# A change to a kernel

A Trainium2 kernel in raw Bass. Each change is traced through the code before it is run; then its result is given, and at the end why.

## The inputs

From the reference program:

~~~python
D_MODEL = 1024
BATCH = 1
SEQ = 256
DEPTH = 2
GDN_HEADS = D_MODEL // 256
GDN_DK = 128
GDN_DV = 128
GDN_CONV = 4
GDN_CHUNK = 64
MOBA_HEADS = D_MODEL // 128
MOBA_DH = 64
MOBA_BLOCK = 256
MOBA_TOPK = 3
MOBA_QCHUNK = 32
ROPE_DIMS = MOBA_DH // 4
ROPE_THETA = 500000.0
GDN_QK_W = GDN_HEADS * GDN_DK
GDN_V_W = GDN_HEADS * GDN_DV
MOBA_W = MOBA_HEADS * MOBA_DH
D_MIX = GDN_V_W + MOBA_W
IN_SPLITS = (GDN_QK_W, GDN_QK_W, GDN_V_W, GDN_HEADS, GDN_HEADS, GDN_V_W, MOBA_W, MOBA_W, MOBA_W)
N_IN = sum(IN_SPLITS)
D_FF = 256 * ((8 * D_MODEL // 3 + 255) // 256)
FFN_CONV = 3
DEEPNORM_ALPHA = (2 * DEPTH) ** 0.25
DEEPNORM_BETA = (8 * DEPTH) ** -0.25
LN_EPS = 1e-5
NORM_EPS = 1e-6
GRID_W = 64
CTX_LEN = 256
N_MIXERS = 2
RET_HEADS = 4
RET_QK_DIM = D_MODEL // RET_HEADS
RET_V_DIM = 2 * D_MODEL // RET_HEADS
RET_CHUNK = 128
NAT_HEAD_DIM = 32
NAT_HEADS = D_MODEL // NAT_HEAD_DIM
NAT_WIN_ROWS = 8
NAT_WIN_COLS = 16
MLP_HIDDEN = 4 * D_MODEL
ROPE_BASE = 10000.0
def setup_inputs(seed=0):
    out = dict(first_inputs(seed))
    for name, value in second_inputs(seed + 1).items():
        if name != "x":
            out[name + "_2"] = value
    return out
def setup_inputs(seed=0):
    import zlib
    import numpy as np
    out = dict(_drawn_inputs(seed))
    spreads = {}
    factors = {'gdn_norm_g': 8.0, 'ffn_conv_b': 8.0, 'ada_b_2': 3.209, 'nat_rpb_2': 64.0}
    for name, (base, spread) in spreads.items():
        noise = np.random.default_rng([zlib.crc32(name.encode()), seed]).standard_normal(out[name].shape)
        drawn = base * np.exp(spread * noise) if base else spread * noise
        out[name] = jnp.asarray(drawn.astype(out[name].dtype))
    for name, factor in factors.items():
        out[name] = (out[name] * factor).astype(out[name].dtype)
    return out
~~~

## The kernel

This version passes the check below. Parts that the changes do not touch are left out, as marked.

~~~python
from contextlib import ExitStack, contextmanager
import concourse.bass as bass
from concourse import mybir
F32 = mybir.dt.float32
F32R = mybir.dt.float32r
ALU = mybir.AluOpType
ACT = mybir.ActivationFunctionType
AX_X = mybir.AxisListType.X
P = 128
D = 1024
KT = D // P
SEQ = 256
# ... lines 13 to 16 left out
HG, CHUNK = 4, 64
# ... lines 18 to 24 left out
NH, ND = 32, 32
GRID_W = 64
# ... lines 27 to 32 left out
C_HALF = C_SIN + NT * 8
C_NAT = C_HALF + 2
C_MISC = C_NAT + GRID_W
C_FOLD = C_MISC + 2
C_REV = C_FOLD + 24
C_SEL = C_REV + P
C_END = C_SEL + 39
# ... lines 40 to 126 left out
        self.name, self.eng = name, eng
# ... lines 128 to 135 left out
    def gives(self, sem, by=1):
        self.made[sem] = self.made.get(sem, 0) + by
        return by
    def takes(self, sem, by=1):
        self.used[sem] = self.used.get(sem, 0) + by
        return self._value("used", self.used, sem)
    def beyond(self, sem, ahead):
        return self._value("used", self.used, sem) + ahead
    def given(self, sem):
        return self._value("made", self.made, sem)
# ... lines 146 to 150 left out
        before = {f"{kind} {sem}": v for kind, counts in kinds for sem, v in counts.items()}
# ... lines 152 to 162 left out
def build(nc, a, out):
    with ExitStack() as ctx:
        held = {}
        def on(name):
            if name not in held:
                held[name] = ctx.enter_context(nc.semaphore(name))
            return held[name]
# ... lines 170 to 172 left out
        cst = sb("cst", [C_END])
# ... lines 174 to 230 left out
        xf1 = sbb("xf1", [NT, KT, P])
# ... lines 232 to 239 left out
        npr = st_("npr", [3, 4, 2 * SEQ])
        npt0 = st_("npt", [4, 4, P])
        pt.close()
        zt_hi = s2("zt_hi", [KT, 2 * SEQ], F32R)
        zt_lo = s2("zt_lo", [KT, 2 * SEQ], F32R)
# ... lines 245 to 267 left out
        xf2 = sm("xf2", [2, KT, P])
# ... lines 269 to 271 left out
        gate_b = sm("gate_b", [2, D])
        pm2.close()
        pc.close()
        pn = ExitStack()
        sn = tensors(pn)
        nv = sn("nv", [2 * NT, D])
# ... lines 278 to 285 stand in the diff
        nb_win = nb[:, SEQ:].rearrange("p (b h s c) -> p b h s c", b=2, h=4, s=6)
        pn.close()
        two.close()
        ps = [ctx.enter_context(nc.psum_tensor(f"ps{i}", [P, 512], F32)) for i in range(8)]
        V, A, G, T = nc.vector, nc.scalar, nc.gpsimd, nc.tensor
        ident = cst[:, C_ID:C_ID + P]
        ones = cst[:, C_ONE:C_ONE + P]
        def heads(ap, n):
            return ap.rearrange("p (h c) -> p h c", h=n)
        def per_head(ap, width):
            return ap.unsqueeze(2).to_broadcast([P, ap.shape[1], width])
        def over_heads(ap, n):
            return ap.unsqueeze(1).to_broadcast([P, n, ap.shape[1]])
        def fetch(sp, halves):
# ... lines 300 to 302 left out
            for n, src in enumerate(halves):
                dst = raw[:, s, n * 1024:(n + 1) * 1024].rearrange("p (k c) -> p k c", k=src.shape[1])
                sp.eng.dma_start(dst, src).then_inc(on(f"raw_full{s}"), sp.gives(f"raw_full{s}", 16))
        def fetch_ada(sp, l):
            for n in range(ADA_UNITS):
# ... lines 308 to 314 left out
                for half, src in enumerate(rows_unit(a["ada_w_2"][l], 4 * (n % 2), 512 * (n // 2))):
                    dst = raw[:, s, half * 1024:(half + 1) * 1024].rearrange("p (k c) -> p k c", k=2)
                    sp.eng.dma_start(dst, src).then_inc(on(f"ada_full{u % RAW_SLOTS}"), 16)
        def after_ada(sp, l, n):
            sp.eng.wait_ge(on("ada_used"), ADA_UNITS * (l + 1) - RAW_SLOTS + n)
        def cols_unit(w, c0, c1):
            v = w.rearrange("(k p) n -> p k n", p=P)
            return [v[:, :, bass.ds(c, P)] for c in (c0, c1)]
        def rows_unit(w, k0, c0, n_k=4, width=512):
            v = w.rearrange("(k p) n -> p k n", p=P)
            h = n_k // 2
            return [v[:, bass.ds(k0 + h * j, h), bass.ds(c0, width)] for j in range(2)]
# ... lines 327 to 362 left out
        def up_unit(pe, outs, x_hi, x_lo, sem, toks=(slice(None), slice(None))):
# ... lines 364 to 372 left out
        def rows_product(pe, outs, x_hi, x_lo, ks, first_k, last_k, sem, n_k=4, width=512, behind_first=None):
# ... lines 374 to 404 left out
        def pe_fold(pe):
            for f in range(4):
                ins = T.matmul(ps[3][:, 24 * f:24 * f + 24], ada_row[:, hs(f)], cst[:, C_FOLD:C_FOLD + 24],
# ... lines 408 to 410 left out
        PROJ_BANK = (2, 0, 4, 2)
# ... lines 412 to 430 left out
        def hs(h):
            return slice(h * P, (h + 1) * P)
        def pe_start(pe):
            pe.eng.wait_ge(on("warm"), pe.takes("warm"))
            pe_warm(3)
            pe.eng.wait_ge(on("ident_in"), pe.takes("ident_in", 16))
            for t in range(NT):
# ... lines 438 to 444 stand in the diff
                T.matmul(ps[6][:, :], a_mat[:, 0, 0:P], a_mat[:, 0, :], start=True, stop=True)
        def pe_params(pe):
            pe.eng.wait_ge(on("rows_in"), pe.takes("rows_in", 16 * 8))
            for n in range(3):
                ins = T.transpose(ps[6][:, hs(n)], rows[:, n, :], ident)
            ins.then_inc(on("par_ps"), pe.gives("par_ps"))
        def pe_params2(pe):
            pe.eng.wait_ge(on("rows2_in"), pe.takes("rows2_in", 80))
            for n in range(2):
                ins = T.transpose(ps[7][:, hs(n)], rows2[:, n, :], ident)
# ... lines 455 to 509 left out
        def pe_step(pe, step):
# ... lines 511 to 594 left out
            elif name == "ws":
                t, lo = n // 2, CHUNK * (n % 2)
                half, tok = slice(lo, lo + CHUNK), slice(n * CHUNK, (n + 1) * CHUNK)
# ... lines 598 to 604 left out
            elif name == "ov":
                t, lo = n // 2, CHUNK * (n % 2)
                half = slice(lo, lo + CHUNK)
# ... lines 608 to 661 left out
        def pe_norm(pe, src, bank=4, fold=False):
# ... lines 663 to 665 left out
            for t in range(NT):
# ... lines 667 to 673 left out
                ins.then_inc(on("xnt_ps"), pe.gives("xnt_ps"))
# ... lines 675 to 736 left out
        def pool_start(pool):
            G.memset(rows[:, :, :], 0.0).then_inc(on("p_step"), pool.gives("p_step"))
            G.memset(rows2[:, :, :], 0.0).then_inc(on("p_step"), pool.gives("p_step"))
            G.memset(cs[:, :, :], 0.0).then_inc(on("cs_zero"), pool.gives("cs_zero"))
            G.memset(lay[:, :], 0.0).then_inc(on("p_step"), pool.gives("p_step"))
# ... lines 742 to 755 left out
        def pool_params(pool, l):
# ... lines 757 to 761 left out
            def load(dst, src, sem="rows_in"):
                e.dma_start(dst, src).then_inc(on(sem), pool.gives(sem, 16))
# ... lines 764 to 781 left out
        def pool_mixer(pool, l):
            if l:
                pool.eng.wait_ge(on("xT"), pool.takes("xT", 2 * NT))
            G.memset(state[:, :], 0.0).then_inc(on("state0"), pool.gives("state0"))
            for step in [*EARLY, *mixer_steps()]:
                name, n = step if isinstance(step, tuple) else (step, 0)
                if name == "ss":
                    pool.eng.wait_ge(on("pow_in"), pool.takes("pow_in"))
                    G.tensor_tensor(gp[:, 64:80], gp[:, 64:80],
                                             cst[:, C_MISC:C_MISC + 1].to_broadcast([P, 16]), ALU.pow).then_inc(
                                                 on("pow_out"), pool.gives("pow_out"))
                elif name == "kv":
                    pool.eng.wait_ge(on("gate_x"), pool.takes("gate_x"))
                    for t in range(NT):
                        pool.eng.wait_ge(on("kv_out"), pool.takes("kv_out"))
                        for dst, at in ((k_bg, 112), (k_dec, 120)):
                            ins = G.tensor_tensor(heads(dst[:, t, :], HG), heads(k_tok[:, t, :], HG),
                                                  per_head(gp[:, at + 4 * t:at + 4 * t + 4], P), ALU.mult)
# ... lines 800 to 809 left out
                elif name == "ob":
                    pool.eng.wait_ge(on("pow_in"), pool.takes("pow_in"))
                    at = 176 + 4 * n
                    G.tensor_tensor(gp[:, at:at + 4], gp[:, at:at + 4],
                                             cst[:, C_MISC:C_MISC + 1].to_broadcast([P, 4]), ALU.pow).then_inc(
                                                 on("pow_out"), pool.gives("pow_out"))
        def pool_level(pool, n, t):
            lev = cst[:, C_LEV + n * P:C_LEV + (n + 1) * P]
            G.tensor_tensor(heads(m_lev[n % 2][:, t, :], HG), heads(att2[:, 0, t, :], HG),
                                     over_heads(lev, HG), ALU.mult).then_inc(on("m_lev"), pool.gives("m_lev"))
        def pool_norm(pool):
            for t in range(NT):
                pool.eng.wait_ge(on("pow_in"), pool.takes("pow_in"))
                c = 32 * t + 16
                G.tensor_tensor(small[:, c:c + 1], small[:, c:c + 1],
                                         cst[:, C_MISC:C_MISC + 1], ALU.pow).then_inc(
                                             on("pow_out"), pool.gives("pow_out"))
        def act_copy(dst, src):
            return A.activation(dst, src, ACT.Copy)
        def act_start(act):
# ... lines 830 to 839 stand in the diff
            act.eng.wait_ge(on("par2_ps"), act.takes("par2_ps"))
            act_copy(par2[:, :, :], ps[7][:, 0:2 * P]).then_inc(on("par2"), act.gives("par2"))
            act.eng.wait_ge(on("par2"), act.given("par2"))
            act.eng.wait_ge(on("cs_zero"), act.takes("cs_zero"))
            A.activation(cs[:, :, 22:24], par2[:, 0, 64:80].rearrange("p (n k) -> p k n", n=2), ACT.Silu).then_inc(
                on("cs_in"), act.gives("cs_in"))
        def act_mixer(act, l):
            act.eng.wait_ge(on("par_ps"), act.takes("par_ps"))
            act_copy(par[:, :, :], ps[6][:, 0:3 * P]).then_inc(on("par"), act.gives("par"))
# ... lines 849 to 866 left out
            for n in range(4):
                split_hi(act)
                act.eng.wait_ge(on("proj_ps"), act.takes("proj_ps"))
                for t in range(NT):
                    src = ps[PROJ_BANK[n] + t][:, :]
                    if n == 0:
                        ins = A.activation(silu_z[:, t, :], src, ACT.Silu)
                    elif n == 3:
                        ins = act_copy(v_tok[:, t, :], src)
                    else:
                        ins = act_copy(qk_tok[:, t, HM * (n - 1):HM * n, :], heads(src, HM))
# ... lines 878 to 881 left out
            for step in mixer_steps():
                if step == ("out", 0):
                    act.eng.wait_ge(on("ada_used"), ADA_UNITS * (l + 1))
                    act_copy(ada_row, ps[5][:, :]).then_inc(on("ada_row"), act.gives("ada_row"))
# ... lines 886 to 890 left out
        def act_step(act, step):
            name, n = step if isinstance(step, tuple) else (step, 0)
            if name == "ss":
                act.eng.wait_ge(on("sums_ps"), act.takes("sums_ps"))
                act_copy(sums_row, ps[7][:, 64:64 + SEQ]).then_inc(on("sums_row"), act.gives("sums_row"))
# ... lines 896 to 917 left out
            elif name == "kn":
                for t in range(NT):
                    act.eng.wait_ge(on("rule_ps"), act.takes("rule_ps"))
                    act_copy(kn[:, :, t * P:(t + 1) * P], heads(ps[2 + t][:, :], HG)).then_inc(
                        on("kn"), act.gives("kn"))
            elif name == "turn":
                for t in range(NT):
                    act.eng.wait_ge(on("rule_ps"), act.takes("rule_ps"))
                    act_copy(att2[:, 0, t, :], ps[t][:, :]).then_inc(on("turn_A"), act.gives("turn_A"))
                    act_copy(att2[:, 1, t, :], ps[2 + t][:, :]).then_inc(on("turn_q"), act.gives("turn_q"))
            elif name == "y":
                for t in range(NT):
                    act.eng.wait_ge(on("yy_ps"), act.takes("yy_ps"))
                    act_copy(dec_y[:, t, :], ps[2 + t][:, :]).then_inc(on("yy"), act.gives("yy"))
            elif name == "uw":
                for t in range(NT):
                    act.eng.wait_ge(on("rule_ps"), act.takes("rule_ps"))
                    act_copy(d_inc[:, t, :], ps[2 + t][:, :]).then_inc(on("a_step"), act.gives("a_step"))
                    act_copy(w_t[:, :, t * P:(t + 1) * P], heads(ps[t][:, :], HG)).then_inc(
                        on("uw"), act.gives("uw"))
            elif name == "out":
                act.eng.wait_ge(on("rule_ps"), act.takes("rule_ps"))
                act_copy(xt_hi[:, 0:HG, n * P:(n + 1) * P], heads(ps[n][:, :], HG)).then_inc(
# ... lines 941 to 954 left out
            elif name == "mb":
                for b in range(2):
                    act.eng.wait_ge(on("att_ps"), act.takes("att_ps"))
                    act_copy(pm_t[:, b, :], ps[6 + b][:, 0:3 * P]).then_inc(on("prob_t"), act.gives("prob_t"))
            elif name == "mc":
                for b in range(2):
                    r = slice(DH * b, DH * b + DH)
                    act.eng.wait_ge(on("att_ps"), act.takes("att_ps"))
                    act_copy(xt_hi[r, 4 + n, :], ps[6 + b][r, 0:2 * P]).then_inc(on("a_hi"), act.gives("a_hi"))
        def act_norm(act, hi, bank=4, mods=None):
            for t in range(NT):
                act.eng.wait_ge(on("xnt_ps"), act.takes("xnt_ps"))
                for g in range(2):
                    src = heads(ps[bank + 2 * t + g][:, :], 4)
                    if mods:
# ... lines 970 to 975 left out
                        src = fine[:, t, 4 * g:4 * g + 4, :]
                    act_copy(hi[:, 4 * g:4 * g + 4, t * P:(t + 1) * P], src).then_inc(
                        on("x_hi"), act.gives("x_hi"))
        def act_context(act, t):
            act.eng.wait_ge(on("xnt_ps"), act.takes("xnt_ps"))
            for k in range(KT):
                A.activation(xf1[:, t, k, :], ps[4 + 2 * t + k // 4][:, hs(k % 4)], ACT.Identity,
# ... lines 983 to 985 left out
            act_copy(zt_hi[:, :, t * P:(t + 1) * P], xf1[:, t, :, :]).then_inc(on("c_hi"), act.gives("c_hi"))
        def act_ffn(act, l):
            def up(j, f):
                act.eng.wait_ge(on("up_ps"), act.takes("up_ps"))
                b = ps[4 + j % 4]
                for g in range(2):
                    A.activation(hid[:, j % 4, g, :], b[:, g * SEQ:(g + 1) * SEQ], ACT.Identity,
                                 scale=par[:, 1, bass.ds(f + FT * g, 1)],
                                 bias=par[:, 1, bass.ds(f + 44 + FT * g, 1)]).then_inc(
# ... lines 995 to 1001 left out
            def up_end(j, f):
                act.eng.wait_ge(on("gated"), act.takes("gated"))
                act_copy(h_hi[:, bass.ds(f, 1), :], hid[:, j % 4, 1:2, :]).then_inc(on("h_hi"), act.gives("h_hi"))
# ... lines 1005 to 1015 left out
                        act_gates(act, (0, 1))
                    if n in (5, 7):
                        act_context(act, (n - 5) // 2)
        def dve_start(dve):
# ... lines 1020 to 1028 stand in the diff
            for _ in range(SPLIT_SLOTS):
                split_lo(dve)
        def taps(dve, dst, src, weights):
            for d, w in enumerate(weights, 1):
                V.scalar_tensor_tensor(dst[:, d:SEQ], src[:, 0:SEQ - d], w, dst[:, d:SEQ], ALU.mult, ALU.add).then_inc(
                    on("v_step"), dve.gives("v_step"))
                dve.eng.wait_ge(on("v_step"), dve.given("v_step"))
        def dve_mixer(dve, l):
            dve.eng.wait_ge(on("par"), dve.takes("par"))
            for u in range(6):
                b = ps[4 + u % 3] if u % 3 < 2 else ps[0]
                dve.eng.wait_ge(on("tap"), dve.takes("tap", 2))
                for g in range(2):
                    f = 2 * u + g
                    dst, src = qkv[:, f, :], b[:, g * SEQ:(g + 1) * SEQ]
                    w = [par[:, 2, 12 * j + f:12 * j + f + 1] for j in (2, 1, 0)]
                    taps(dve, dst, src, w if g == 0 else w[:2])
                V.scalar_tensor_tensor(dst[:, 3:SEQ], src[:, 0:SEQ - 3], w[2], dst[:, 3:SEQ],
                                               ALU.mult, ALU.add).then_inc(on("conv"), dve.gives("conv"))
# ... lines 1048 to 1064 left out
        def dve_step(dve, step):
# ... lines 1066 to 1069 left out
            if name == "ss":
                dve.eng.wait_ge(on("ss_ps"), dve.takes("ss_ps"))
                tsc(two_by(gp[:, 64:80]), two_by(ps[7][:, 320:352])[:, :, 8:16], NORM_EPS, None, ALU.add).then_inc(
                    on("pow_in"), dve.gives("pow_in"))
            elif name == "gate":
                V.tensor_copy(two_by(gp[:, 0:16]), two_by(ps[7][:, 320:352])[:, :, 0:8]).then_inc(on("v_step"), dve.gives("v_step"))
                dve.eng.wait_ge(on("v_step"), dve.given("v_step"))
                tt(two_by(gp[:, 32:40]), two_by(gp[:, 0:16])[:, :, 0:4], over_heads(lay[:, 4:8], NT), ALU.add).then_inc(
# ... lines 1078 to 1083 left out
                V.scalar_tensor_tensor(x, x, 0.0, gp[:, 56:64], ALU.max, ALU.add).then_inc(
# ... lines 1085 to 1088 left out
                tsc(gp[:, 24:32], gp[:, 24:32], 1.0, None, ALU.add).then_inc(on("v_step"), dve.gives("v_step"))
                dve.eng.wait_ge(on("v_step"), dve.given("v_step"))
                V.reciprocal(gp[:, 24:32], gp[:, 24:32]).then_inc(on("v_step"), dve.gives("v_step"))
# ... lines 1092 to 1103 left out
            elif name == "gsum":
# ... lines 1105 to 1107 left out
                tt(gp[:, 120:128], gp[:, 96:104], gp[:, 88:96], ALU.subtract).then_inc(
# ... lines 1109 to 1116 left out
                for t in range(NT):
                    dve.eng.wait_ge(on("grow_ps"), dve.takes("grow_ps"))
                    tt(heads(dec_y[:, t, :], HG), heads(ps[t][:, :], HG),
                                per_head(gp[:, 88 + 4 * t:92 + 4 * t], P), ALU.subtract).then_inc(
# ... lines 1121 to 1124 left out
                for t in range(NT):
                    dve.eng.wait_ge(on("gate_act"), dve.takes("gate_act"))
                    d = heads(dec_y[:, t, :], HG)
                    tt(heads(d_inc[:, t, :], HG), d, over_heads(cst[:, C_INC:C_INC + P], HG), ALU.mult).then_inc(
                        on("v_step"), dve.gives("v_step"))
                    tt(heads(d_beta[:, t, :], HG), d, over_heads(cst[:, C_STR:C_STR + P], HG), ALU.mult).then_inc(
                        on("v_step"), dve.gives("v_step"))
                    dve.eng.wait_ge(on("v_step"), dve.given("v_step"))
                    tt(heads(d_beta[:, t, :], HG), heads(d_beta[:, t, :], HG),
                               per_head(gp[:, 24 + 4 * t:28 + 4 * t], P), ALU.mult).then_inc(
                                   on("v_step"), dve.gives("v_step"))
            elif name == "kv":
                for t in range(NT):
                    dve.eng.wait_ge(on("kv_ps"), dve.takes("kv_ps"))
                    tt(heads(k_tok[:, t, :], HG), heads(ps[2 + t][:, :], HG),
                               per_head(gp[:, 68 + 8 * t:72 + 8 * t], P), ALU.mult).then_inc(
                                   on("v_step"), dve.gives("v_step"))
                    tt(heads(v_beta[:, t, :], HG), heads(ps[4 + 2 * t][:, :], HG),
                               per_head(gp[:, 24 + 4 * t:28 + 4 * t], P), ALU.mult).then_inc(
# ... lines 1144 to 1152 left out
            elif name == "turn":
                dve.eng.wait_ge(on("v_step"), dve.given("v_step"))
                for t in range(NT):
                    id4 = over_heads(ident, HG)
                    xi, xti = heads(x_inv[:, t, :], HG), heads(xt_inv[:, t, :], HG)
                    tt(xi, heads(a_mat[:, t, :], HG), over_heads(cst[:, C_M1:C_M1 + P], HG), ALU.mult).then_inc(
                        on("v_step"), dve.gives("v_step"))
                    dve.eng.wait_ge(on("v_step"), dve.given("v_step"))
                    tt(xi, id4, xi, ALU.subtract).then_inc(on("v_step"), dve.gives("v_step"))
                    dve.eng.wait_ge(on("turn_A"), dve.takes("turn_A"))
                    tt(heads(m_lev[1][:, t, :], HG), heads(att2[:, 0, t, :], HG),
                       over_heads(cst[:, C_LEV + P:C_LEV + 2 * P], HG), ALU.mult).then_inc(
                           on("m_lev"), dve.gives("m_lev"))
                    tt(xti, heads(att2[:, 0, t, :], HG), over_heads(cst[:, C_LEV:C_LEV + P], HG), ALU.mult).then_inc(
                        on("v_step"), dve.gives("v_step"))
                    dve.eng.wait_ge(on("v_step"), dve.given("v_step"))
                    tt(xti, id4, xti, ALU.subtract).then_inc(on("x_inv"), dve.gives("x_inv"))
            elif name == "x":
                dve.eng.wait_ge(on("x_inv"), dve.given("x_inv"))
                dve.eng.wait_ge(on("v_step"), dve.given("v_step"))
                for t in range(NT):
                    dve.eng.wait_ge(on("xx_ps"), dve.takes("xx_ps"))
                    if n < 5:
                        tt(x_inv[:, t, :], x_inv[:, t, :], ps[t][:, :], ALU.subtract).then_inc(
                            on("v_step"), dve.gives("v_step"))
                    tt(xt_inv[:, t, :], xt_inv[:, t, :], ps[2 + t][:, :], ALU.subtract).then_inc(
                        on("x_inv"), dve.gives("x_inv"))
            elif name == "ws":
                t, lo = n // 2, CHUNK * (n % 2)
                half = slice(lo, lo + CHUNK)
# ... lines 1183 to 1185 left out
                tt(a_mat[half, t, :], d_inc[half, t, :], ps[4][half, :], ALU.subtract).then_inc(
                    on("v_new"), dve.gives("v_new"))
            elif name == "ov":
                t, c = n // 2, 144 + 4 * n
                dve.eng.wait_ge(on("os_ps"), dve.takes("os_ps"))
                if n < N_CHUNKS - 1:
# ... lines 1192 to 1195 left out
                    tt(heads(state[:, :], HG), heads(state[:, :], HG), per_head(gp[:, c:c + 4], P), ALU.mult).then_inc(
# ... lines 1197 to 1199 left out
                    tt(state[:, :], state[:, :], ps[4][:, :], ALU.add).then_inc(on("state"), dve.gives("state"))
# ... lines 1201 to 1289 left out
        def dve_norm(dve, halves, n, hi, lo, fine=None, behind_sums=None):
# ... lines 1291 to 1319 left out
            for t in range(NT):
                for g in range(2):
                    dve.eng.wait_ge(on("x_hi"), dve.takes("x_hi"))
                    x = (slice(None), slice(4 * g, 4 * g + 4), slice(t * P, (t + 1) * P))
                    src = fine[:, t, 4 * g:4 * g + 4, :] if fine is not None else heads(ps[4 - bank + 2 * t + g][:, :], 4)
# ... lines 1325 to 1328 left out
        def dve_ffn(dve):
            def up(j, f):
                b = ps[4 + j % 4]
                dve.eng.wait_ge(on("tap_f"), dve.takes("tap_f", 2))
                for d in (1, 2):
                    for g in range(2):
                        dst, src = hid[:, j % 4, g, :], b[:, g * SEQ:(g + 1) * SEQ]
# ... lines 1336 to 1365 left out
        def dve_coef(dve, n, gain, bias, l, chunk, stream, sem="v_step"):
# ... lines 1367 to 1399 left out
        def pe_turned(pe, src, banks, ends_unit=False):
# ... lines 1401 to 1441 left out
        def half(c):
# ... lines 1443 to 1458 left out
                V.tensor_tensor(yt, yt, gate, ALU.mult).then_inc(on("v_step"), dve.gives("v_step"))
                dve.eng.wait_ge(on("v_step"), dve.given("v_step"))
            else:
                sem = "v_step" if form == "fresh" else "y_add"
# ... lines 1463 to 1465 left out
                V.tensor_tensor(x, x, yt, ALU.add).then_inc(on("v_step"), dve.gives("v_step"))
# ... lines 1467 to 1588 left out
        ALL, LAT = (0, 1, 2, 3), (2, 3)
# ... lines 1590 to 1739 left out
        def dve_head(dve, h, last_head):
# ... lines 1741 to 1793 left out
            if last_head:
                dve.eng.wait_ge(on("y_add"), dve.given("y_add"))
                dve.eng.wait_ge(on("xc_in"), dve.takes("xc_in", 16))
                dve.eng.wait_ge(on("gate_b"), dve.takes("gate_b", 4))
# ... lines 1798 to 1811 left out
            tsc(r_stat[:, :, 8:9], r_stat[:, :, 7:8], LN_EPS, None, ALU.add).then_inc(
# ... lines 1813 to 1815 left out
            for t in ALL:
                c = 12 * t
                tsc(rv[:, t, :], ps[4 + t][:, :], rsm[:, c + 6:c + 7], rsm[:, c + 8:c + 9],
                            ALU.subtract, ALU.mult).then_inc(on("v_step"), dve.gives("v_step"))
# ... lines 1820 to 1824 left out
            for t in ALL:
                dve.eng.wait_ge(on("rt_hi"), dve.takes("rt_hi"))
                x = slice(t * P, (t + 1) * P)
                V.tensor_tensor(rt_lo[:, :, x], heads(ps[4 + t][:, :], 4), rt_hi[:, :, x].bitcast(F32),
                                ALU.subtract).then_inc(on("rt"), dve.gives("rt"))
        def pool_ret(pool):
            with pool.turns("ret", RH):
                pool.eng.wait_ge(on("pow_in"), pool.takes("pow_in"))
                G.tensor_tensor(r_stat[:, :, 8], r_stat[:, :, 8],
                                         cst[:, C_MISC:C_MISC + 1].to_broadcast([P, 4]), ALU.pow).then_inc(
# ... lines 1835 to 1909 left out
        def act_mlp(act, tiles):
            streams = sorted({stream_of(t) for t in tiles})
            n_tok = len(tiles) * P
            def step(what, b, c):
                for j in range(2):
                    if what == "up":
# ... lines 1916 to 1920 left out
                        for f in range(2):
                            act.eng.wait_ge(on("hm"), act.takes("hm"))
                            act_copy(hh_hi[:, b, 2 * j + f, 0:n_tok], hm[:, 2 * j + f, 0:n_tok]).then_inc(
# ... lines 1924 to 1930 left out
        def dve_mlp(dve, tiles):
            n_tok = len(tiles) * P
            streams = sorted({stream_of(t) for t in tiles})
            def step(what, b, c):
                if c is last_down:
                    return
                for j in range(2):
                    if what == "up":
# ... lines 1939 to 1945 left out
                        for f in range(2):
                            dve.eng.wait_ge(on("hh_hi"), dve.takes("hh_hi"))
                            V.tensor_tensor(hh_lo[:, b, 2 * j + f, 0:n_tok], hm[:, 2 * j + f, 0:n_tok],
                                                    hh_hi[:, b, 2 * j + f, 0:n_tok].bitcast(F32), ALU.subtract).then_inc(
                                                        on("hh"), dve.gives("hh"))
                    else:
                        dve.eng.wait_ge(on("y_add"), dve.given("y_add"))
                        dve_add(dve, j, tiles, down_banks(j, tiles))
                        split_lo(dve)
                        if j == 0 and dve.loop is None:
                            dve.eng.wait_ge(on("y_add"), dve.given("y_add"))
                            dve.eng.wait_ge(on("gate_b"), dve.takes("gate_b", 2 * len(streams)))
                            dve_ahead(dve, 0, tiles)
# ... lines 1959 to 1966 stand in the diff
            dve_half(dve, 0, 2, 4, "ahead")
            dve_half(dve, 0, 3, 5, "ahead")
            dve_half(dve, 1, 2, 6, "added")
            dve_half(dve, 1, 3, 7, "added")
            dve.eng.wait_ge(on("gn2_in"), dve.takes("gn2_in", 128))
            for t in LAT:
                dve.eng.wait_ge(on("pow_out"), dve.takes("pow_out"))
                o = 32 * (t % 2)
                V.scalar_tensor_tensor(y[:, t, :], x_of(t), small[:, o + 12:o + 13], gn2[:, 0, :],
                                       ALU.subtract, ALU.mult).then_inc(on("v_step"), dve.gives("v_step"))
                dve.eng.wait_ge(on("v_step"), dve.given("v_step"))
                V.scalar_tensor_tensor(x_of(t), y[:, t, :], small[:, o + 16:o + 17], gn2[:, 1, :],
                                       ALU.mult, ALU.add).then_inc(on("x_out"), dve.gives("x_out"))
        NF = D // P
        GROUPS = 2 * NF
        T_BANK = (4, 5, 6)
        def sp_nat(sp):
            w, w_o = a["nat_w_in_2"][0], a["nat_w_o_2"][0]
            for c in range(2):
                for j in range(2):
                    fetch(sp, rows_unit(w, 4 * j, 2 * D + 512 * c))
            for f in range(NF):
                fetch(sp, cols_unit(w, f * P, f * P + D))
# ... lines 1990 to 2015 stand in the diff
                if ready:
                    pe.eng.wait_ge(on(ready), pe.takes(ready))
                x = slice(t * P, (t + 1) * P)
                for j, k in enumerate(ks):
                    w = slice(512 * j, 512 * j + 512)
                    first, last = three(outs[t], x_hi[:, k, x], x_lo[:, k, x], hi[:, w], lo[:, w],
# ... lines 2022 to 2026 left out
        def pe_nat(pe):
            rows_by_tile(pe, [ps[t][:, :] for t in ALL], zt_hi, zt_lo, range(4), True, False, ready="zT")
            for c in range(2):
                for j in range(1 - c, 2):
                    rows_product(pe, [[ps[4 * c + t][:, :]] for t in ALL], zt_hi, zt_lo, range(4 * j, 4 * j + 4),
                                 j == 0, j == 1, "proj_ps" if j else None)
            pe.eng.wait_ge(on("nv"), pe.takes("nv", 4))
            for f in range(NF):
# ... lines 2035 to 2037 left out
                up_unit(pe, [ps[2 * (f % 2)][:, 0:SEQ], ps[2 * (f % 2) + 1][:, :]], zt_hi, zt_lo, "nqk_ps",
                        (slice(SEQ, 2 * SEQ), slice(None)))
# ... lines 2040 to 2046 left out
            def scores(g):
                f, t = g // 2, g % 2
                if g:
                    pe.eng.wait_ge(on("n_min"), 4 * g)
                for h in range(4):
                    r = slice(ND * h, ND * h + ND)
                    ins = T.matmul(ps[h][:, :], nq[r, f, t * P:(t + 1) * P], nk[r, f, :], start=True, stop=True)
                ins.then_inc(on("ns_ps"), pe.gives("ns_ps"))
# ... lines 2055 to 2080 stand in the diff
                if g < GROUPS:
                    scores(g)
                if 2 <= g < GROUPS + 2:
                    turned(g - 2)
                if g >= 3:
                    values(g - 3)
            pe.eng.wait_ge(on("nt"), NF)
            for c in range(2):
                rows_product(pe, [[ps[2 * c + t][:, :]] for t in range(NT)], nt_hi, nt_lo, range(4), True, False, None)
                rows_by_tile(pe, [ps[2 * c + t][:, :] for t in range(NT)], nt_hi, nt_lo, range(4, 8), False, True,
# ... lines 2091 to 2098 left out
        def act_nat(act):
            for c in range(2):
                split_hi(act)
                if c == 0:
                    split_hi(act)
                    act.eng.wait_ge(on("zs_new"), act.takes("zs_new", 2 * len(ALL)))
                act.eng.wait_ge(on("proj_ps"), act.takes("proj_ps"))
                for t in ALL:
                    act_copy(nv[:, t, 512 * c:512 * c + 512], ps[4 * c + t][:, :]).then_inc(
                        on("nv"), act.gives("nv"))
            for f in range(NF):
                split_hi(act)
                act.eng.wait_ge(on("nqk_ps"), act.takes("nqk_ps"))
                src = ps[2 * (f % 2)][:, 0:SEQ].rearrange("p (g c) -> p g c", c=GRID_W)[:, :, ::-1]
                A.activation(nq[:, f, :].rearrange("p (g c) -> p g c", c=GRID_W), src, ACT.Copy,
                             scale=ND ** -0.5).then_inc(on("n_q"), act.gives("n_q"))
                if f == 1:
                    act_gates(act, (0,))
            def exponents(g, hs_):
                for h in hs_:
                    act.eng.wait_ge(on("n_min"), 4 * g + h + 1)
                    A.activation(npr[:, g % 3, h, :], npr[:, g % 3, h, :], ACT.Exp, scale=-1.0,
                                 bias=nsm[:, g % 3, h:h + 1], accum_out=nsm[:, g % 3, 4 + h:5 + h]).then_inc(
                                     on("n_exp"), act.gives("n_exp"))
            def take(g, h):
                act.eng.wait_ge(on("nt_ps"), 4 * g + h + 1)
                act_copy(npt[g % 2][:, h, :, :], heads(ps[T_BANK[(4 * g + h) % 3]][:, :], 4)).then_inc(
                    on("n_pt_act"), act.gives("n_pt_act"))
            for g in range(GROUPS + 4):
# ... lines 2128 to 2134 stand in the diff
                    exponents(g, (0, 1))
                if 2 <= g < GROUPS + 2:
# ... lines 2137 to 2142 stand in the diff
                split_hi(act)
            for n, t in enumerate(LAT):
                act_turned(act, t, (4 + 2 * n, 5 + 2 * n), 6)
        def dve_nat(dve):
            split_lo(dve)
            split_lo(dve)
            split_lo(dve)
            dve.eng.wait_ge(on("zs_new"), dve.takes("zs_new", len(ALL)))
            for f in range(NF):
                split_lo(dve)
                dve.eng.wait_ge(on("nqk_ps"), dve.takes("nqk_ps"))
# ... lines 2154 to 2161 stand in the diff
                    at = SEQ + (((f % 2) * 4 + h) * 6 + 2 - 2 * t) * GRID_W
                    zero_and_win = bass.AP(nb, 0, [[nb.shape[1], P], [at, 2], [1, SEQ]])
                    V.tensor_tensor_reduce(npr[:, s_, h, :].rearrange("p (a c) -> p a c", a=2),
                                           ps[h][:, :].rearrange("p (a c) -> p a c", a=2), zero_and_win,
                                           -1.0, 3.0e38, ALU.add, ALU.min, nsm[:, s_, h:h + 1]).then_inc(
                                               on("n_min"), dve.gives("n_min"))
            def take(g, h):
# ... lines 2169 to 2197 stand in the diff
                split_lo(dve)
            dve.eng.wait_ge(on("gate_b"), dve.takes("gate_b", 2))
            open_hh(dve)
            for c in range(2):
                for n, t in enumerate(LAT):
# ... lines 2203 to 2213 left out
        def _(eng):
            sp = Lane("sync", eng)
            eng.dma_start(cst[:, C_ID:C_ID + P], a["table_1"][:, C_ID:C_ID + P]).then_inc(
# ... lines 2217 to 2232 left out
        def _(eng):
# ... lines 2234 to 2237 left out
            eng.dma_start(cst[:, P:C_END], a["table_1"][:, P:C_END]).then_inc(on("cst_in"), pool.gives("cst_in", 16))
# ... lines 2239 to 2291 left out
        def _(eng):
# ... lines 2293 to 2304 left out
            def context():
                for t in range(NT):
                    dve.eng.wait_ge(on("c_hi"), dve.takes("c_hi"))
                    x = (slice(None), slice(None), slice(t * P, (t + 1) * P))
                    V.tensor_tensor(zt_lo[x], xf1[:, t, :, :], zt_hi[x].bitcast(F32), ALU.subtract).then_inc(
# ... lines 2310 to 2355 left out
~~~

## The check

Each version is built for the chip and then run in the instruction-level simulator with its race detector on. The run must end, and the outputs must be finite and agree with the reference within bounds. A version can fail by a data race, a semaphore race, a deadlock, NaN or inf, wrong values, a read of memory that it has not written, or a refusal by the build. The simulator fills memory that was never written with NaN and refuses most reads of bytes that still belong to an earlier tile.

## Change 1, to the kernel above

~~~diff
--- before.py
+++ after.py
@@ -278,8 +278,8 @@
         nq = sn("nq", [KT, SEQ])
         nk = sn("nk", [KT, 2 * SEQ])
         nb = sn("nb", [SEQ + 2 * 4 * 6 * GRID_W])
-        nd = gate_b[:, 1, :].rearrange("p (b h q) -> p b h q", b=2, h=4)
-        nt_hi = sn("nt_hi", [KT, SEQ], F32R)
+        nr = gate_b[:, 1, 0:2 * SEQ].rearrange("p (b q) -> p b q", b=2)
+        nt_hi = sn("a_hi", [KT, SEQ], F32R)
         nt_lo = sn("nt_lo", [KT, SEQ], F32R)
         nsm = sn("nsm", [3, 12])
         npt = [npt0, xc[:, :, :].rearrange("p t n -> p (t n)").rearrange("p (h k q) -> p h k q", h=4, k=4)]
@@ -438,7 +438,7 @@
                 pe.eng.wait_ge(on(f"x_in{t}"), pe.takes(f"x_in{t}", 16))
                 for k in range(KT):
                     ins = T.transpose(ps[2 * t + k // 4][:, hs(k % 4)], xs[:, t, k * P:(k + 1) * P], ident)
-                ins.then_inc(on("x0_ps"), pe.gives("x0_ps"))
+                ins.then_inc(on("xnt_ps"), pe.gives("xnt_ps"))
             pe_warm(4)
         def pe_warm(n):
             for _ in range(n):
@@ -830,10 +830,10 @@
             act.started = 0
             act.used["w_used"] = 1
             for t in range(NT):
-                act.eng.wait_ge(on("x0_ps"), act.takes("x0_ps"))
+                act.eng.wait_ge(on("xnt_ps"), act.takes("xnt_ps"))
                 for g in range(2):
                     act_copy(xt_hi[:, 4 * g:4 * g + 4, t * P:(t + 1) * P], heads(ps[2 * t + g][:, :], 4)).then_inc(
-                        on("start_hi"), act.gives("start_hi"))
+                        on("x_hi"), act.gives("x_hi"))
             for _ in range(SPLIT_SLOTS):
                 split_hi(act)
         def act_params2(act):
@@ -1020,9 +1020,9 @@
             dve.eng.sem_inc(on("w_split"), RAW_SLOTS)
             V.memset(a_mat[:, 0, :], 0.0).then_inc(on("warm"), dve.gives("warm"))
             for t in range(NT):
-                dve.eng.wait_ge(on("x0_ps"), dve.takes("x0_ps"))
+                dve.eng.wait_ge(on("xnt_ps"), dve.takes("xnt_ps"))
                 for g in range(2):
-                    dve.eng.wait_ge(on("start_hi"), dve.takes("start_hi"))
+                    dve.eng.wait_ge(on("x_hi"), dve.takes("x_hi"))
                     x = (slice(None), slice(4 * g, 4 * g + 4), slice(t * P, (t + 1) * P))
                     V.tensor_tensor(xt_lo[x], heads(ps[2 * t + g][:, :], 4), xt_hi[x].bitcast(F32),
                                             ALU.subtract).then_inc(on("x0"), dve.gives("x0"))
@@ -1959,8 +1959,8 @@
                 if what == "up" and dve.loop is None and c == 0:
                     dve.eng.wait_ge(on("zs_new"), dve.takes("zs_new", len(tiles)))
                     for t in tiles:
-                        V.memset(y[:, t, :], 0.0).then_inc(on("y_zero"), dve.gives("y_zero"))
-                    dve.eng.wait_ge(on("y_zero"), dve.given("y_zero"))
+                        V.memset(y[:, t, :], 0.0).then_inc(on("v_step"), dve.gives("v_step"))
+                    dve.eng.wait_ge(on("v_step"), dve.given("v_step"))
             mlp_program(dve, f"mlp{len(tiles)}", step)
             dve.eng.wait_ge(on("y_add"), dve.given("y_add"))
         def dve_final(dve):
@@ -1990,26 +1990,30 @@
             for c in range(2):
                 for j in range(2):
                     fetch(sp, rows_unit(w_o, 4 * j, 512 * c))
+            for f in range(2, NF):
+                sp.eng.wait_ge(on("n_min"), 8 * (f - 1))
+                nb_windows(sp, f)
         def pool_nat(pool):
             pool.eng.wait_ge(on("zs_new"), pool.given("zs_new"))
             G.memset(nb[:, 0:SEQ], 0.0).then_inc(on("p_step"), pool.gives("p_step"))
             pool.eng.wait_ge(on("p_step"), pool.given("p_step"))
-            rpb = a["nat_rpb_2"]
+            for f in range(2):
+                nb_windows(pool, f)
             for f in range(NF):
                 b = f % 2
-                if f >= 2:
-                    pool.eng.wait_ge(on("n_min"), 8 * (f - 1))
+                for h in range(4):
+                    pool.eng.wait_ge(on(f"nb_in{h}"), pool.takes(f"nb_in{h}", 32))
+                    G.tensor_tensor(nb_win[:, b, h, :, :], nb_win[:, b, h, :, :],
+                                    over_heads(cst[:, C_NAT:C_NAT + GRID_W], 6), ALU.add).then_inc(
+                                        on("n_bias"), pool.gives("n_bias"))
+        def nb_windows(lane, f):
+            rpb = a["nat_rpb_2"]
+            for h in range(4):
                 for half in range(2):
-                    for h in range(4):
-                        src = bass.AP(rpb.tensor, (4 * f + h) * 15 * 31 + (5 - half) * 31 + 15 - (GRID_W - 1),
-                                        [[1, GRID_W], [31, 6], [1, GRID_W]])
-                        pool.eng.dma_start(nb_win[half * GRID_W:(half + 1) * GRID_W, b, h, :, :], src).then_inc(
-                            on("nb_in"), pool.gives("nb_in", 16))
-                pool.eng.wait_ge(on("nb_in"), pool.takes("nb_in", 128))
-                for h in range(4):
-                    ins = G.tensor_tensor(nb_win[:, b, h, :, :], nb_win[:, b, h, :, :],
-                                          over_heads(cst[:, C_NAT:C_NAT + GRID_W], 6), ALU.add)
-                ins.then_inc(on("n_bias"), pool.gives("n_bias"))
+                    src = bass.AP(rpb.tensor, (4 * f + h) * 15 * 31 + (5 - half) * 31 + 15 - (GRID_W - 1),
+                                  [[1, GRID_W], [31, 6], [1, GRID_W]])
+                    lane.eng.dma_start(nb_win[half * GRID_W:(half + 1) * GRID_W, f % 2, h, :, :], src).then_inc(
+                        on(f"nb_in{h}"), lane.gives(f"nb_in{h}", 16))
         def rows_by_tile(pe, outs, x_hi, x_lo, ks, first_k, last_k, ready=None, sem=None):
             hi, lo = unit_slot(pe)
             for t in range(len(outs)):
@@ -2055,26 +2059,31 @@
                 if g < 2:
                     pe_keep(7, 3)
             def turned(g):
-                pe.eng.wait_ge(on("n_diag"), g + 1)
                 for h in range(4):
                     i = 4 * g + h
+                    pe.eng.wait_ge(on("n_exp"), i + 1)
                     if i >= 3:
                         pe.eng.wait_ge(on("n_pt_act" if h % 2 else "n_pt_dve"), (i - 3) // 2 + 1)
                     for k in range(4):
-                        ins = T.matmul(ps[T_BANK[i % 3]][:, hs(k)], npr[:, g % 3, h, hs(k)], nd[:, g % 2, h, :],
-                                       start=True, stop=True)
+                        ins = T.transpose(ps[T_BANK[i % 3]][:, hs(k)], npr[:, g % 3, h, hs(k)], ident)
                     ins.then_inc(on("nt_ps"), pe.gives("nt_ps"))
             def values(g):
                 f, t = g // 2, g % 2
                 pe.eng.wait_ge(on("n_pt_act"), 2 * (g + 1))
                 pe.eng.wait_ge(on("n_pt_dve"), 2 * (g + 1))
                 if f and t == 0:
-                    pe.eng.wait_ge(on("nt"), f)
+                    pe.eng.wait_ge(on("n_div"), f)
                 for k in range(4):
                     for h in range(4):
                         r = slice(ND * h, ND * h + ND)
                         ins = T.matmul(ps[7][r, t * P:(t + 1) * P], nv[:, k, f * P + ND * h:f * P + ND * h + ND],
                                        npt[g % 2][:, h, k, :], start=k == 0, stop=k == 3)
+                pe.eng.wait_ge(on("n_inv"), g + 1)
+                for h in range(4):
+                    r = slice(ND * h, ND * h + ND)
+                    ins = T.matmul(ps[7][r, SEQ + t * P:SEQ + (t + 1) * P],
+                                   nsm[:, g % 3, 8 + h:9 + h].to_broadcast([P, ND]), cst[:, C_REV:C_REV + P],
+                                   start=True, stop=True)
                 if t:
                     ins.then_inc(on("no_ps"), pe.gives("no_ps"))
             for g in range(GROUPS + 3):
@@ -2128,7 +2137,9 @@
                 if g >= 4 and g % 2:
                     f = (g - 4) // 2
                     act.eng.wait_ge(on("no_ps"), act.takes("no_ps"))
-                    act_copy(nt_hi[:, f, :], ps[7][:, 0:SEQ]).then_inc(on("nt_hi"), act.gives("nt_hi"))
+                    act_copy(nr[:, f % 2, :].rearrange("p (g c) -> p g c", c=GRID_W),
+                             ps[7][:, 0:SEQ].rearrange("p (g c) -> p g c", c=GRID_W)[:, :, ::-1]).then_inc(
+                                 on("n_val"), act.gives("n_val"))
                 if 2 <= g < GROUPS + 2:
                     take(g - 2, 0)
                 if g < GROUPS:
@@ -2137,6 +2148,10 @@
                     take(g - 2, 2)
                 if g < GROUPS:
                     exponents(g, (2, 3))
+                if g >= 4 and g % 2:
+                    f = (g - 4) // 2
+                    act.eng.wait_ge(on("n_div"), act.takes("n_div"))
+                    act_copy(nt_hi[:, f, :], nr[:, f % 2, :]).then_inc(on("a_hi"), act.gives("a_hi"))
                 if g == GROUPS:
                     split_hi(act)
             for _ in range(4):
@@ -2154,8 +2169,8 @@
                 V.tensor_copy(nk[:, f, :], ps[2 * (f % 2) + 1][:, :]).then_inc(on("n_k"), dve.gives("n_k"))
             def biased(g, hs_):
                 f, t, s_ = g // 2, g % 2, g % 3
-                if t == 0 and hs_[0] == 0:
-                    dve.eng.wait_ge(on("n_bias"), dve.takes("n_bias"))
+                if t == 0:
+                    dve.eng.wait_ge(on("n_bias"), dve.takes("n_bias", 2))
                 if hs_[0] == 0:
                     dve.eng.wait_ge(on("ns_ps"), dve.takes("ns_ps"))
                 for h in hs_:
@@ -2169,29 +2184,33 @@
                 dve.eng.wait_ge(on("nt_ps"), 4 * g + h + 1)
                 V.tensor_copy(npt[g % 2][:, h, :, :], heads(ps[T_BANK[(4 * g + h) % 3]][:, :], 4)).then_inc(
                     on("n_pt_dve"), dve.gives("n_pt_dve"))
-            def diagonals(g):
+            def nt_end(f):
+                dve.eng.wait_ge(on("a_hi"), dve.takes("a_hi"))
+                V.tensor_tensor(nt_lo[:, f, :], nr[:, f % 2, :], nt_hi[:, f, :].bitcast(F32),
+                                ALU.subtract).then_inc(on("nt"), dve.gives("nt"))
+            def inverse(g):
                 dve.eng.wait_ge(on("n_exp"), 4 * (g + 1))
-                V.reciprocal(nsm[:, g % 3, 8:12], nsm[:, g % 3, 4:8]).then_inc(on("v_step"), dve.gives("v_step"))
-                dve.eng.wait_ge(on("v_step"), dve.given("v_step"))
-                V.tensor_tensor(nd[:, g % 2, :, :], over_heads(cst[:, C_REV:C_REV + P], 4),
-                                per_head(nsm[:, g % 3, 8:12], P), ALU.mult).then_inc(
-                                    on("n_diag"), dve.gives("n_diag"))
-            for g in range(GROUPS + 4):
+                V.reciprocal(nsm[:, g % 3, 8:12], nsm[:, g % 3, 4:8]).then_inc(on("n_inv"), dve.gives("n_inv"))
+            for g in range(GROUPS + 5):
                 if g < GROUPS:
                     biased(g, (0, 1))
                 if 2 <= g < GROUPS + 2:
                     take(g - 2, 1)
                 if g < GROUPS:
                     biased(g, (2, 3))
-                if g >= 4 and g % 2:
+                if g >= 4:
                     f = (g - 4) // 2
-                    dve.eng.wait_ge(on("nt_hi"), dve.takes("nt_hi"))
-                    V.tensor_tensor(nt_lo[:, f, :], ps[7][:, 0:SEQ], nt_hi[:, f, :].bitcast(F32),
-                                    ALU.subtract).then_inc(on("nt"), dve.gives("nt"))
+                    r = nr[:, f % 2, :]
+                    if g % 2:
+                        dve.eng.wait_ge(on("n_val"), dve.takes("n_val"))
+                        V.tensor_tensor(r, r, ps[7][:, SEQ:2 * SEQ], ALU.mult).then_inc(
+                            on("n_div"), dve.gives("n_div"))
+                    elif f:
+                        nt_end(f - 1)
                 if 2 <= g < GROUPS + 2:
                     take(g - 2, 3)
                 if 1 <= g <= GROUPS:
-                    diagonals(g - 1)
+                    inverse(g - 1)
                 if g == GROUPS:
                     split_lo(dve)
             for _ in range(2):
~~~

### Trace

1. The diff, hunk by hunk.
 - `nd` becomes `nr`, `gate_b[:, 1, 0:512]` seen as [P, 2, 256]. `nt_hi` gets the tensor name "a_hi".
 - `x0_ps` becomes `xnt_ps` and `start_hi` becomes `x_hi`, in the PE, ACT and DVE starts. `y_zero` becomes `v_step`.
 - Bias windows: loads for f=0,1 are issued by Pool and for f=2..7 by SP. Semaphore `nb_in` becomes `nb_in0..3`. `n_bias` is raised once per head.
 - `turned` uses `T.transpose` with `ident`. `values` adds a matmul of the inverse sums into ps[7] columns 256:512.
 - ACT copies ps[7] reversed into `nr` (`n_val`), and later `nr` to `nt_hi` (`a_hi`).
 - DVE: `n_bias` is taken by 2; `diagonals` becomes `inverse` (`n_inv`); there is a multiply into `nr` (`n_div`), and `nt_end` one trip later.

2. Renamed start semaphores. Each of the two PE groups ends with one `xnt_ps` increment, and ACT and DVE wait for 1 and then 2 with their own counters. Later `xnt_ps` increments come from the same PE queue, after those two. ACT gives `x_hi` four times and DVE takes four. Could a later user meet these waits early? The first two increments of `xnt_ps` are these, as `pe_norm` comes later in PE order. This closes.

3. `v_step` for `y_zero`. Memsets on DVE raise `v_step`, then `wait_ge(on("v_step"), dve.given("v_step"))` waits for every increment made on the lane. The count is full, so no memset is outstanding. This closes.

4. Reversal arithmetic. `nq` is stored reversed inside groups of 64, so npr rows are reversed queries. The transpose keeps that order; value columns in ps[7][:, 0:256] are reversed, and ACT's `[:, :, ::-1]` puts them right. The added matmul gives sum over p of inv[p]*rev[p, c] on 32 partitions, that is, the inverse in restored order, if C_REV is the same reversal as when it served `nd`. The multiply then matches. The table's contents are left out, but its previous use did the same job.

5. PSUM flags in bank 7. For each t, quadrant r gets k=0 start, k=1..3, then the sum matmul with start=True. The Trainium skill's PSUM page says such a start clears bits over the bank and quadrant, not data. The group for that quadrant already ended at k=3, so no partial sum is lost. For t=1 the new start again clears only bits. This closes.

6. Bank 7 across engines. ACT reads after `no_ps`, raises `n_val`; DVE waits for `n_val`, reads columns 256:512, raises `n_div`; `values` with t=0 waits for `n_div` >= f. For f=1 PE waits for 1, which is f=0's multiply. No two engines touch the bank together.

7. `nsm` slot reuse. `values(g)` reads slot g%3 on PE trip g+3; `inverse(g+3)` writes it on DVE trip g+4, after `biased(g+4)` waited for `ns_ps` of `scores(g+4)`, which PE issues behind `values(g)`. For g=12, DVE trip 16 has `take(14, 1)`, which waits for `turned(14)` on PE trip 16, behind `values(12)` of trip 15. TensorE matmuls complete in order, so this closes.

8. `nr` reuse and the last trip. `nr[f%2]` is written again for f+2 after `values` for that f+2, which waited for `n_div` >= f+2; that multiply (f+1) is on DVE trip 2f+7, behind `nt_end(f)` on trip 2f+6. DVE is FIFO. The last trip, g=20, gives f=8 and `nt_end(7)`, so `nt` reaches 8 as PE expects. `n_div` on ACT at trip g follows `n_val` on the same trip, with no cycle.

9. `n_bias`. Pool raises it 4 per f; DVE takes 2 for heads 0,1 and 2 more for heads 2,3 at t=0. For f=0 the waits are 2 and 4, for f=1 6 and 8. Pool's instructions complete per instruction in head order. Counts agree.

10. Window loads, first trips. Pool runs `for f in range(2): nb_windows(pool, f)` with no wait between. For head 0 that queues two DMAs of f=0 and two of f=1, all with `then_inc(on(f"nb_in{h}"), ...16)`: 64 in flight on `nb_in0`. Then Pool waits for `pool.takes("nb_in0", 32)`, value 32. Can increments of f=1 fill that 32? The Trainium skill's DMA page says each of 16 engines posts its own +1, that nothing orders DMAs across the engines, and that two DMAs in flight on one semaphore let a wait pass before the earlier has landed. So 32 can be reached as, say, 28 from f=0 and 4 from f=1. The previous code issued 8 DMAs, waited for all 128, and only then issued the next f, so the total was exact. Nothing in the printed lines replaces that.

11. The same with SP. For f=2, SP waits for `n_min` >= 8. That count needs g=0 and g=1 only, hence `n_bias` >= 4, hence Pool's waits for f=0. It does not need Pool to have passed `nb_in0` >= 64 for f=1. SP then raises `nb_in0` by 32 from another queue while f=1's loads may be in flight, so the wait for 64 can be met by f=2's increments. At f=3, `n_min` >= 16 covers f=1, but f=2's wait for 96 is open against f=3's increments in the same way. Are the buffers safe at least? Slot f%2 is rewritten only after its biased reads, so the overwrite is ordered behind those reads. The semaphore counts are not.

12. SP order. The f>=2 windows sit behind the `w_o` fetches, whose slot waits are left out; whether those could stall until trip 16 is not shown, so nothing rests on it.

13. Weighing. Start names, `v_step`, PSUM flags, `nsm`, `nr` and the trip counts close. What stays open is `nb_in{h}`: two f values share one semaphore in flight, from Pool alone at f=0,1 and from Pool and SP afterwards. The consequence could also be a read of an unlanded window by the Pool add, but the wait itself is ambiguous on every schedule the detector considers, starting at the first `nb_in0` wait. The forecast is a semaphore race.

Verdict before the run: it fails with a semaphore race (chance of passing: 9 in 100).

### Result

The version failed with a semaphore race.

~~~text
SemaphoreRace: Pool (I-1273) waits for semaphore $114 nb_in0 >= 32, which can be met by Pool (I-1256) (incremented it to 16), Pool (I-1257) (incremented it to 32) and also by Pool (I-1264) (incremented it to 48), Pool (I-1265) (incremented it to 64): on hardware the wait may pass after either.
~~~

## Trying a fix

Step 10 found it: I-1256 and I-1257 are f=0's two `nb_in0` loads, I-1264 and I-1265 are f=1's, all before the wait for 32. Step 11's SP overlap is the same slip. Here each slot parity gets its own counts; pairing heads does that with four names.

~~~diff
--- before.py
+++ after.py
@@ -2003,5 +2003,7 @@
                 b = f % 2
                 for h in range(4):
-                    pool.eng.wait_ge(on(f"nb_in{h}"), pool.takes(f"nb_in{h}", 32))
+                    if h % 2 == 0:
+                        landed = f"nb_in{2 * b + h // 2}"
+                        pool.eng.wait_ge(on(landed), pool.takes(landed, 64))
                     G.tensor_tensor(nb_win[:, b, h, :, :], nb_win[:, b, h, :, :],
                                     over_heads(cst[:, C_NAT:C_NAT + GRID_W], 6), ALU.add).then_inc(
@@ -2010,9 +2012,10 @@
             rpb = a["nat_rpb_2"]
             for h in range(4):
+                landed = f"nb_in{2 * (f % 2) + h // 2}"
                 for half in range(2):
                     src = bass.AP(rpb.tensor, (4 * f + h) * 15 * 31 + (5 - half) * 31 + 15 - (GRID_W - 1),
                                   [[1, GRID_W], [31, 6], [1, GRID_W]])
                     lane.eng.dma_start(nb_win[half * GRID_W:(half + 1) * GRID_W, f % 2, h, :, :], src).then_inc(
-                        on(f"nb_in{h}"), lane.gives(f"nb_in{h}", 16))
+                        on(landed), lane.gives(landed, 16))
         def rows_by_tile(pe, outs, x_hi, x_lo, ks, first_k, last_k, ready=None, sem=None):
             hi, lo = unit_slot(pe)
~~~

Four loads of 16 make each wait's 64 exact. SP's loads for f+2 follow `n_min` >= 8 * (f + 1), hence DVE's biased reads, `n_bias` and both waits of f, so their increments are ordered later. Four semaphores remain, and two raises of `n_bias` still serve each head pair. The main risk is a hidden fault: a stall of SP behind the `w_o` fetches, whose slot waits are left out, or one in the new `nr` handoffs. Both look unlikely. Chance of passing: 83 in 100.

The patched version stopped with an error in the simulator.

~~~text
RuntimeError: Attempt to update semaphore #114 nb_in0 but it's being used by a software dma
~~~

### A second try, on top of the first

The run got past the first wait on `nb_in0` that raised the race; what stopped it is another fault. The message names an update of semaphore 114, `nb_in0`, while a software DMA uses it. Only `nb_windows` raises that name: Pool raises it for f=0, and SP raises it for f=2, since `2 * (f % 2) + h // 2` gives 0 again. The Trainium skill's DMA page makes Pool's DMAs software generated and SP's hardware generated, so SP's f=2 load is the update refused. Change 1 mixed the lanes when it passed both to one `nb_windows`, and the first try kept that. This repair separates the names by lane as well as by slot parity. Four names suffice when one serves the eight loads of an f: 0 and 1 for Pool, 2 and 3 for SP. The built version already held four.

~~~diff
--- before.py
+++ after.py
@@ -2002,8 +2002,7 @@
             for f in range(NF):
                 b = f % 2
+                landed = f"nb_in{min(f, 2 + f % 2)}"
+                pool.eng.wait_ge(on(landed), pool.takes(landed, 128))
                 for h in range(4):
-                    if h % 2 == 0:
-                        landed = f"nb_in{2 * b + h // 2}"
-                        pool.eng.wait_ge(on(landed), pool.takes(landed, 64))
                     G.tensor_tensor(nb_win[:, b, h, :, :], nb_win[:, b, h, :, :],
                                     over_heads(cst[:, C_NAT:C_NAT + GRID_W], 6), ALU.add).then_inc(
@@ -2011,6 +2010,6 @@
         def nb_windows(lane, f):
             rpb = a["nat_rpb_2"]
+            landed = f"nb_in{min(f, 2 + f % 2)}"
             for h in range(4):
-                landed = f"nb_in{2 * (f % 2) + h // 2}"
                 for half in range(2):
                     src = bass.AP(rpb.tensor, (4 * f + h) * 15 * 31 + (5 - half) * 31 + 15 - (GRID_W - 1),
~~~

Pool alone raises `nb_in0` and `nb_in1`, once each by 128. SP alone raises `nb_in2` for f=2, 4, 6 and `nb_in3` for f=3, 5, 7, and each later batch follows `n_min`, hence the wait that counted the earlier one. The semaphore total equals the built version's. Waits become one per f, while `n_bias` still rises per head. A fault hidden later, in the `w_o` order or the `nr` handoffs, remains the risk. Chance of passing: 84 in 100.

The patched version passed the check.

The pass confirms that Pool and SP can load the windows once names are split by lane and parity; the patched version was not run on a chip. It cures both faults: each wait for 128 counts one whole batch, and the next batch on that name comes after that wait. It gives up the change's per-head wait on the loads, so head 0's add now waits for all four heads. Names per head pair, slot parity and lane would keep part of that; this was not run.

## Why change 1 failed

The rule of the first fault is on the Trainium skill's DMA page: engines finish independently, so two DMAs in flight on one semaphore can pass a wait before the first has landed, with stale reads measured on trn2. Before the change one lane issued one f and waited for all 128 before the next. A chip could be harmed: Pool could add onto bytes not yet landed, or a late load could overwrite the sum. That harm is not run here.

The second fault's rule comes from the first try's run: the simulator refused SP's update of a semaphore that Pool's software DMAs use, while Pool's own eight loads may all raise one name, as the passing version shows. The DMA page makes Pool's DMAs software generated and SP's hardware generated, so a semaphore should serve DMAs of one kind. Before the change only Pool raised `nb_in` in the printed lines, so both rules held.

The trace in hindsight. Steps 10 and 11 hold, and step 10 decided the forecast. The race of step 11 was not reported, since the run stopped at the earlier wait. The patched version lacks it, because f=2 and f=3 no longer share a name with each other or with f=1. Step 11 also saw SP raising Pool's semaphore from another queue, but took it as a question of counts; that the simulator refuses the mix showed only in the first try. Step 4 rested on the left-out contents of the table and step 12 on left-out slot waits; neither carried the finding. The patched version leaves the hunks of steps 2 to 8 as they were, and its pass supports those closures in the simulator, as it does step 9's counts.

To carry over. When loads are split onto per-head semaphores or issued ahead, count all increments that can be in flight before each wait: one that the wait does not count must be ordered after that wait, or after all the increments that the wait counts. Loads that one wait counts together may be in flight together. A wait that protects the buffer's reuse, such as `n_min` here, orders new increments only behind the waits that it covers: before the loads of f it covers the wait of f-2, not that of f-1. When loads move to another lane, check also that no semaphore is shared between software and hardware generated DMAs.
